# A change to a kernel

A Trainium2 kernel in raw Bass. Each change is traced through the code before it is run; then its result is given, and at the end why.

## The inputs

From the reference program:

~~~python
D_MODEL = 1024
BATCH = 1
SEQ = 512
DEPTH = 1
CHUNK = 64
EPS = 1e-6
NEG = -1e30
SWA_HEADS = 8
SWA_KV_HEADS = 2
SWA_HEAD_DIM = 64
SWA_WINDOW = 128
SWA_WINDOW_CHUNKS = SWA_WINDOW // CHUNK
MLA_HEADS = 8
MLA_Q_RANK = 256
MLA_KV_RANK = 128
MLA_NOPE_DIM = 64
MLA_ROPE_DIM = 32
MLA_V_DIM = 64
MLA_Q_BLOCK = 128
ROPE_THETA = 10000.0
SWA_Q_COLS = SWA_HEADS * SWA_HEAD_DIM
SWA_KV_COLS = SWA_KV_HEADS * SWA_HEAD_DIM
IN_COLS = SWA_Q_COLS + 2 * SWA_KV_COLS + MLA_Q_RANK + MLA_KV_RANK + MLA_ROPE_DIM
D_MIX = SWA_HEADS * SWA_HEAD_DIM + MLA_HEADS * MLA_V_DIM
PEER_HEADS = 8
PEER_N_KEYS = 128
PEER_N_EXPERTS = PEER_N_KEYS * PEER_N_KEYS
PEER_KEY_DIM = 128
PEER_TOPK = 16
PEER_TOKEN_BLOCK = 128
kernel_name = "hybrid_swa_mla_peer_adaln_block"
_drawn_inputs = setup_inputs
def setup_inputs(seed: int = 0) -> dict:
    key = jax.random.key(seed)
    ks = jax.random.split(key, 24)
    f32 = jnp.float32
    L = DEPTH
    def nrm(k, shape, scale):
        return jax.random.normal(k, shape, f32) * scale
    def gain(k, shape):
        return 1.0 + 0.05 * jax.random.normal(k, shape, f32)
    x = jax.random.normal(ks[0], (BATCH, SEQ, D_MODEL), f32)
    c = jax.random.normal(ks[1], (BATCH, D_MODEL), f32)
    positions = (jnp.arange(SEQ, dtype=jnp.int32)[None, :]
                 + jax.random.randint(ks[2], (BATCH, 1), 0, 1024, dtype=jnp.int32))
    return {
        'x': x,
        'c': c,
        'positions': positions,
        'w_ada': nrm(ks[3], (L, D_MODEL, 6 * D_MODEL), 0.5 * D_MODEL ** -0.5),
        'b_ada': nrm(ks[4], (L, 6 * D_MODEL), 0.02),
        'norm1_g': gain(ks[5], (L, D_MODEL)),
        'norm2_g': gain(ks[6], (L, D_MODEL)),
        'w_in': nrm(ks[7], (L, D_MODEL, IN_COLS), D_MODEL ** -0.5),
        'swa_q_norm': gain(ks[8], (L, SWA_HEAD_DIM)),
        'swa_k_norm': gain(ks[9], (L, SWA_HEAD_DIM)),
        'swa_sinks': nrm(ks[10], (L, SWA_HEADS), 1.0),
        'mla_q_a_norm': gain(ks[11], (L, MLA_Q_RANK)),
        'mla_kv_a_norm': gain(ks[12], (L, MLA_KV_RANK)),
        'mla_w_uq': nrm(ks[13], (L, MLA_Q_RANK, MLA_HEADS * (MLA_NOPE_DIM + MLA_ROPE_DIM)), MLA_Q_RANK ** -0.5),
        'mla_w_ukv': nrm(ks[14], (L, MLA_KV_RANK, MLA_HEADS * (MLA_NOPE_DIM + MLA_V_DIM)), MLA_KV_RANK ** -0.5),
        'mla_q_norm': gain(ks[15], (L, MLA_NOPE_DIM + MLA_ROPE_DIM)),
        'mla_k_norm': gain(ks[16], (L, MLA_NOPE_DIM + MLA_ROPE_DIM)),
        'w_out': nrm(ks[17], (L, D_MIX, D_MODEL), D_MIX ** -0.5),
        'peer_w_query': nrm(ks[18], (L, D_MODEL, PEER_HEADS * PEER_KEY_DIM), D_MODEL ** -0.5),
        'peer_sub_keys': nrm(ks[19], (L, PEER_HEADS, 2, PEER_N_KEYS, PEER_KEY_DIM // 2), (PEER_KEY_DIM // 2) ** -0.5),
        'peer_u': nrm(ks[20], (L, PEER_N_EXPERTS, D_MODEL), D_MODEL ** -0.5),
        'peer_v': nrm(ks[21], (L, PEER_N_EXPERTS, D_MODEL), PEER_HEADS ** -0.5),
    }
def setup_inputs(seed=0):
    import zlib
    import numpy as np
    out = dict(_drawn_inputs(seed))
    spreads = {}
    factors = {'norm1_g': 4.591,
     'swa_q_norm': 6.842,
     'swa_k_norm': 7.026,
     'mla_q_a_norm': 8.0,
     'mla_kv_a_norm': 4.289,
     'mla_q_norm': 8.0,
     'mla_k_norm': 8.0,
     'norm2_g': 5.47}
    for name, (base, spread) in spreads.items():
        noise = np.random.default_rng([zlib.crc32(name.encode()), seed]).standard_normal(out[name].shape)
        drawn = base * np.exp(spread * noise) if base else spread * noise
        out[name] = __import__('jax').numpy.asarray(drawn.astype(out[name].dtype))
    for name, factor in factors.items():
        out[name] = (out[name] * factor).astype(out[name].dtype)
    return out
~~~

## The kernel

This version passes the check below. Parts that the changes do not touch are left out, as marked.

~~~python
import concourse.bass as bass
from concourse import mybir
from concourse.alu_op_type import AluOpType as ALU
from contextlib import ExitStack
F32 = mybir.dt.float32
F32R = mybir.dt.float32r
I32 = mybir.dt.int32
U32 = mybir.dt.uint32
ACT = mybir.ActivationFunctionType
X = mybir.AxisListType.X
P = 128
D = 1024
T = 512
KD = D // P
TT = T // P
EPS = 1e-6
# ... lines 17 to 19 left out
MH, NOPE, ROPE, VD = 8, 64, 32, 64
QK = NOPE + ROPE
# ... lines 22 to 29 left out
PH, NK, KTOP, PD = 8, 128, 16, 64
NT = NK
HB = 4
CH = 512
# ... lines 34 to 37 left out
XR = P // XT
TD = ND * P - XT
SLOTS = PH * KTOP
SU = SLOTS + SLOTS // XR
S0, SEARCH, BUILD, GP, GB = 11, 17, P // (2 * HB), 16, 4
NROWS = 7
NC = KTOP // 2 * (KTOP + 1)
MASKED = 1e33
PW = 260
PI2_A, PI2_B, PI2_C = 6.28125, 0.0019350051879882812, 3.019916050e-07
ROUND = 12582912.0
# ... lines 49 to 55 stand in the diff
        def sem(name):
            return ctx.enter_context(nc.semaphore(name))
        BASE = 16512
        END = 229344
        def region(start, entries):
            out, at = [], start
            for name, shape, dt in entries:
                size = 4
                for s in shape[1:]:
                    size *= s
                out.append(nc.alloc_sbuf_tensor_at(name, shape, dt, offset=at))
# ... lines 67 to 77 stand in the diff
        (m_late,), _ = region(at0, [("m_late", [P, 2, 2 * MH, QK], F32)])
        (wlo0, whi0, wlo2), _ = region(at0, [("wlo0", [P, KD, CH], F32R), ("whi0", [P, KD, CH], F32R), ("wlo2", [P, KD, CH], F32R)])
        (oTlo,), _ = region(at1, [("oTlo", [P, KD, T], F32R)])
        (z, qkc, wuq, wukv, kvm, m2, distm, pb, qkT, g_swa, g_cq, g_ckv, g_mla, trig, posq,
         posqf, ss, rz, mss, mrz, nm, sm, rsm, sinks, freq, ropet), _ = region(at2, [
            ("z", [P, TT, IN_COLS], F32), ("qkc", [P, 2, 4, T], F32),
            ("wuq", [P, 2, MH * QK], F32), ("wukv", [P, MH * (NOPE + VD)], F32),
# ... lines 85 to 91 stand in the diff
            ("freq", [P, ROPE // 2], F32), ("ropet", [P, 3, 2 * MH, ROPE // 2], F32)])
        def heads(tt):
            return m2[:, tt, :, :] if tt < 2 else m_late[:, tt - 2, :, :]
# ... lines 95 to 111 left out
        (qpT,), _ = region(at1, [("qpT", [P, PH, T], F32)])
        (h2hi, h2lo), at3 = region(at2, [("h2hi", [P, KD, T], F32R), ("h2lo", [P, KD, T], F32R)])
        (y_more,), _ = region(at2, [("y_more", [P, D], F32)])
        (h2T,), at_h = region(at3, [("h2T", [P, KD, T], F32)])
        (skT, rstd2), at_h = region(at_h, [("skT", [P, PH, NK], F32), ("rstd2", [P, T], F32)])
# ... lines 117 to 123 stand in the diff
            ("sixf", [P, 2, PH, KTOP], F32), ("best", [P, PH, KTOP], F32), ("bi", [P, PH, KTOP], U32),
            ("bia", [P, 2, PH, KTOP], U32), ("qr", [P, 2, PH, KTOP], F32), ("IJW", [P, 3, PH, KTOP], F32),
            ("eW", [P, PH, KTOP], F32), ("eS", [P, PH], F32), ("eR", [P, PH], F32)])
        (eq,), at_q = region(at_t, [("eq", [P, 2, PH, KTOP, KTOP], F32)])
# ... lines 128 to 141 left out
        row_res, _ = region(BASE, [(f"row_res{b}", [P, D], F32) for b in range(4)])
# ... lines 143 to 153 left out
        ps = ctx.enter_context(nc.psum_tensor("ps", [P, 8, 512], F32))
        ada_ps = ps[:, 7, 0:6 * KD]
# ... lines 156 to 160 left out
        keys = nc.dram_tensor("keys", (TT, P, 2 * PH * NK), F32).ap()
        x_in = sem("x_in")
        c_in = sem("c_in")
        small_in = sem("small_in")
        up_in = sem("up_in")
        chunk_in = [sem(f"chunk_in{i}") for i in range(6)]
        chunk_used = [sem(f"chunk_used{i}") for i in range(6)]
        acc_done = sem("acc_done")
        const = sem("const")
# ... lines 170 to 178 stand in the diff
        z_sb = sem("z_sb")
        z_stat = sem("z_stat")
# ... lines 181 to 187 left out
        zq_sb = sem("zq_sb")
# ... lines 189 to 197 left out
        m_ready = sem("m_ready")
        mt_ps = sem("mt_ps")
        mt_sb = sem("mt_sb")
# ... lines 201 to 238 left out
        s_out = [sem(f"s_out{b}") for b in range(2)]
# ... lines 240 to 251 left out
        row_in = [sem(f"row_in{b}") for b in range(NROWS)]
# ... lines 253 to 271 left out
        dve_step = sem("dve_step")
# ... lines 273 to 275 left out
        chunks, slot, place, uses = [], [], {}, [0] * 6
        for kind, j, at in (("ada", 2, 0), ("ada", 3, 1), ("ada", 0, 3), ("ada", 1, 4), ("in", 1, 2), ("in", 2, 0), ("in", 0, 1),
                            ("ada", 4, 3), ("ada", 5, 4), ("ada", 8, 3), ("ada", 9, 4), ("out", 0, 2), ("out", 1, 0),
                            ("ada", 6, 5), ("ada", 7, 5), ("query", 0, 2), ("query", 1, 0), ("ada", 10, 5), ("ada", 11, 5)):
            place[kind, j] = len(chunks)
            chunks.append((kind, weights_of[kind], j, min(CH, weights_of[kind].shape[1] - j * CH)))
# ... lines 282 to 295 stand in the diff
        def heads_of(kind):
            return 2 if kind == "s" else 1
# ... lines 298 to 313 left out
        build_at = {p: S0 + (p - 1) * (SEARCH + BUILD) + SEARCH for p in range(1, TT)}
# ... lines 315 to 322 left out
        row_step = []
# ... lines 324 to 328 left out
        more_at = tail_at + 5 + (SU - SLOTS) // 3
        row_step = row_step[:SLOTS] + [tail_at + 2 + j // 3 for j in range(SU - SLOTS)] + \
# ... lines 331 to 349 left out
        def _(sp):
            def load_chunk(n):
                at, before = slot[n]
                if before:
                    sp.wait_ge(chunk_used[at], before)
                _, w, j, cols = chunks[n]
                sp.dma_start(chunk(n)[:, :, 0:cols],
                             w[:, j * CH:j * CH + cols].rearrange("(k p) n -> p k n", p=P)).then_inc(chunk_in[at], 16)
            sp.dma_start(cT[:], c).then_inc(c_in, 16)
            sp.dma_start(res[:], xT).then_inc(x_in, 16)
# ... lines 360 to 363 left out
            sp.wait_ge(mt_ps, 4 * TT)
            load_chunk(place["out", 1])
            sp.wait_ge(o_sb, NU)
            for n in range(place["ada", 6], place["ada", 10]):
                load_chunk(n)
            sp.wait_ge(mix_ps, KD)
            sp.dma_start(skT[:], sub_keys).then_inc(sk_in, 16)
            def load_tile(m):
                if 3 <= m < NT + 3:
                    sp.wait_ge(*low_done(m - 3))
                elif m >= NT + 3:
                    sp.wait_ge(v_lo, m - NT - 2)
                src = u_tiles[m] if m < NT else v_tiles[m - NT]
                sp.dma_start(raw[m % 3][:], src).then_inc(t_in[m % 3], 16)
# ... lines 378 to 380 left out
            load_chunk(place["ada", 11])
            load_tile(2)
            sp.wait_ge(x1_ready, KD)
# ... lines 384 to 390 stand in the diff
                sp.dma_start(gates[p - 1, :, part_, :], stage[:, part_, :]).then_inc(g_out, 16)
            def load_weights(n):
                if n >= 4:
                    sp.wait_ge(c_mul, n - 3)
                if n % GB == 0:
                    b = n // GB
                    sp.dma_start(gate[b % 2][:], gates[:, :, n:n + GB, :].rearrange("a p i t -> p a i t")).then_inc(gate_in[b % 2], 16)
                sp.wait_ge(a_out[n % 2], 16 * (n // 2 + 2))
                sp.dma_start(act_in[n % 4][:], gelus[n]).then_inc(act_back[n % 4], 16)
            for m in range(3, NT + 2):
                load_tile(m)
                for p in range(1, TT):
                    if m == search_at[p - 1] + 10:
                        sp.wait_ge(s_free, p)
                        sp.wait_ge(s_out[p % 2], 16 * ((p + 1) // 2))
                        sp.dma_start(s[:].rearrange("p a n -> p (a n)"), keys[p]).then_inc(s_in, 16)
# ... lines 407 to 409 left out
                if m == build_at[TT - 1] + 6:
                    sp.wait_ge(more_ready, 1)
                    sp.dma_start(more[0], Ef[P - XT:P, :]).then_inc(more_out, 16)
                    sp.dma_start(more[1], IJW[P - XT:P, 2, :, :].rearrange("p h k -> p (h k)")).then_inc(more_out, 16)
                if m == build_at[TT - 1] + 8:
                    sp.wait_ge(more_out, 32)
                    sp.dma_start(E2[:].bitcast(F32), more[0].rearrange("t (r k) -> (t r) k", r=XR)).then_inc(more_in, 16)
                    sp.dma_start(wg[:, SLOTS:SU], more[1].rearrange("t (r k) -> (t r) k", r=XR)).then_inc(more_in, 16)
                if m == tail_at + 4:
                    sp.wait_ge(oh_used, NGROUPS + 2)
                    sp.wait_ge(g_out, 16 * GP * (ND - 1))
# ... lines 421 to 427 left out
            sp.wait_ge(row_used, 2 * SU)
            sp.dma_start(res[:], x1).then_inc(x1_in, 16)
            for d in range(KD):
                sp.wait_ge(y_sb, d + 1)
                sp.dma_start(outT[d], res[:, d, :]).then_inc(out_done, 16)
# ... lines 433 to 439 stand in the diff
            nc.gpsimd.memset(ident[:], 0.0).then_inc(pool_step, 1)
            pool.wait_ge(pool_step, 1)
            nc.gpsimd.affine_select(out=ident[:], in_=ident[:], compare_op=ALU.not_equal, fill=1.0, base=0,
                                    pattern=[[-1, P]], channel_multiplier=1).then_inc(const, 1)
            def sum_squares(out, squares, ready, done, count):
                for k in range(1, count):
# ... lines 446 to 448 left out
                    nc.gpsimd.tensor_tensor(out, squares[:, 0, :] if k == 1 else out, squares[:, k, :], ALU.add).then_inc(done, 1)
            sum_squares(rstd1, hT, sq1, sq1_sum, KD)
            for tt in range(TT):
# ... lines 452 to 455 left out
                nc.gpsimd.tensor_copy(mk[:, :, NOPE:QK],
                                      z[:, tt, Z_KR:Z_KR + ROPE].unsqueeze(1).to_broadcast([P, MH, ROPE])).then_inc(m_built, 1)
# ... lines 458 to 461 left out
            def gather(g):
# ... lines 463 to 466 left out
                if g >= NROWS:
                    pool.wait_ge(row_used, g - NROWS + 1)
# ... lines 469 to 471 left out
                at = E[:, slot_:slot_ + 1] if slot_ < SLOTS else E2[:, slot_ - SLOTS:slot_ - SLOTS + 1]
                nc.gpsimd.indirect_dma_start(rows[g % NROWS], None, table,
                                             bass.IndirectOffsetOnAxis(ap=at, axis=0)).then_inc(row_in[g % NROWS], 16)
            g = 0
# ... lines 476 to 482 stand in the diff
                gather(g)
                g += 1
        @block.scalar
        def _(act):
            steps = [0]
            def settled(ins):
                steps[0] += 1
                ins.then_inc(act_step, 1)
                act.wait_ge(act_step, steps[0])
            act.sem_inc(gelu_done, 1)
            act.sem_inc(g_sb, 2)
            for b in range(2):
                act.sem_inc(a_out[b], 16)
            act.dma_start(b_cols[:], b_ada).then_inc(small_in, 16)
            act.dma_start(g1[:], norm1_g).then_inc(small_in, 16)
            act.dma_start(g2[:], norm2_g).then_inc(small_in, 16)
            act.dma_start(posq[:], position_cols).then_inc(small_in, 16)
            act.dma_start(g_swa[:, 0, :], swa_q_norm.partition_broadcast(P)).then_inc(small_in, 16)
# ... lines 501 to 516 stand in the diff
            act.dma_start(wuq[:], mla_w_uq.rearrange("(k p) n -> p k n", p=P)).then_inc(up_in, 16)
            act.dma_start(wukv[:], mla_w_ukv).then_inc(up_in, 16)
            def copy_z(n, tt):
                q = z_order.index(n) * TT + tt
                cols = chunks[place["in", n]][3]
# ... lines 522 to 526 left out
                nc.scalar.activation(dst, src, ACT.Copy).then_inc(z_sb, 1)
# ... lines 528 to 545 left out
            nc.scalar.activation(rz[:, :, SH:12], rz[:, :, SH:12], ACT.Sqrt).then_inc(z_sd, 1)
            copy_z(0, 0)
            square_queries(0)
            for tt in range(TT):
                act.wait_ge(zt_ps, tt + 1)
                nc.scalar.activation(kcT[:, :, tt * P:(tt + 1) * P], ps[:, tt, :].rearrange("p (g t) -> p g t", g=4),
                                     ACT.Copy).then_inc(zt_sb, 1)
            def copy_projections(tt):
# ... lines 554 to 556 left out
                nc.scalar.activation(mq[:, 512:768], ps[:, 1, 0:256], ACT.Copy).then_inc(up_sb, 1)
                act.wait_ge(up_ps, 2 * tt + 2)
                nc.scalar.activation(kvm[:, tt, :], ps[:, 2:4, :].rearrange("p a b -> p (a b)"), ACT.Copy).then_inc(up_sb, 1)
# ... lines 560 to 562 left out
            def root_heads(tt):
                act.wait_ge(m_var, tt + 1)
                nc.scalar.activation(mrz[:], mrz[:], ACT.Sqrt).then_inc(m_sd, 1)
            def copy_heads(tt):
# ... lines 567 to 573 stand in the diff
                                     ACT.Copy).then_inc(zq_sb, 1)
            def root_queries(tt):
                act.wait_ge(z_var, 2 + tt)
                nc.scalar.activation(rz[:, tt, 0:SH], rz[:, tt, 0:SH], ACT.Sqrt).then_inc(z_sd, 1)
# ... lines 578 to 588 left out
            root_heads(1)
            act.wait_ge(chunk_used[0], 2)
            copy_projections(2)
# ... lines 592 to 607 stand in the diff
            def exponentials(u):
                kind, b, _, _ = units[u]
                act.wait_ge(biased, u + 1)
# ... lines 611 to 621 left out
            def copy_pt(u):
                kind, b, _, _ = units[u]
# ... lines 624 to 627 left out
                nc.scalar.activation(pt[:, u % 2, slots_, :], ps[:, 4 + u % 2, :].rearrange("p (s q) -> p s q", q=P)[:, slots_, :],
                                     ACT.Copy).then_inc(pt_sb, 1)
            exponentials(0)
            whi, n = parts["out", 0][0], place["out", 0]
            for u in range(NU):
# ... lines 633 to 635 left out
                if u == 16:
                    act.wait_ge(chunk_in[slot[n][0]], 16 * (slot[n][1] + 1))
                    act.wait_ge(chunk_used[1], uses[1])
# ... lines 639 to 644 left out
                if 24 <= u < 24 + KD // 2:
                    nc.scalar.activation(oThi[:, u - 24, :], oT[:, u - 24, :], ACT.Copy).then_inc(o_hi, 1)
            def high_w(key):
                n = place[key]
                act.wait_ge(chunk_in[slot[n][0]], 16 * (slot[n][1] + 1))
                nc.scalar.activation(parts[key][0][:], chunk(n), ACT.Copy).then_inc(w_hi, 1)
            act.wait_ge(o_sb, NU)
# ... lines 652 to 657 stand in the diff
                if k == 4:
                    high_w(("query", 0))
            act.wait_ge(ms2, 1)
            nc.scalar.activation(rstd2[:], ps[:, 5, :], ACT.Sqrt, bias=eps[:], scale=1.0 / D).then_inc(sd2, 1)
            for k in range(KD):
                act.wait_ge(h2_scaled, k + 1)
                nc.scalar.activation(h2hi[:, k, :], h2T[:, k, :], ACT.Identity,
# ... lines 665 to 670 stand in the diff
            def high(m):
                act.wait_ge(t_in[m % 3], 16 * (m // 3 + 1))
# ... lines 673 to 676 left out
                nc.scalar.activation(hi[m % 3][:], raw[m % 3][:], ACT.Copy).then_inc(t_hi, 1)
            act.wait_ge(const, 3)
            act.wait_ge(chunk_used[5], uses[5])
# ... lines 680 to 688 stand in the diff
                last.then_inc(s_copied, 1)
                if p == 0:
# ... lines 691 to 693 left out
            act.sem_inc(gelu_done, 1)
            def gelu(n):
                act.wait_ge(a_ps, n + 1)
                act.wait_ge(a_out[n % 2], 16 * (n // 2 + 1))
                nc.scalar.activation(act_out[n % 2][:], ps[:, DOT_BANKS[n % 2], 0:TD], ACT.Gelu).then_inc(gelu_done, 1)
                act.wait_ge(gelu_done, n + 3)
                act.dma_start(gelus[n], act_out[n % 2][:]).then_inc(a_out[n % 2], 16)
            def weigh_one_hot(p, i, half):
# ... lines 702 to 705 left out
                for t in range(HB):
                    col = (2 * i + half) * HB + t
                    last = nc.scalar.activation(ohW[half][:, t, :], eqI[:, half, t, :], ACT.Copy, scale=wS[:, col:col + 1])
                last.then_inc(ohw_ready, 1)
            def copy_gates(p, i, half):
                q, col = group(p, i, half), (2 * i + half) * HB
                act.wait_ge(oh_used, q + 3)
                nc.scalar.activation(stage[:, :, col:col + HB],
                                     ps[:, 2 + half, :].rearrange("p (t i) -> p i t", t=HB), ACT.Copy).then_inc(g_sb, 1)
# ... lines 715 to 717 left out
            def high_c(n):
# ... lines 719 to 721 left out
                nc.scalar.activation(chi[n % 4][:], cf[n % 2][:], ACT.Copy).then_inc(c_hi, 1)
            high(2)
            for n in range(NT):
                if n >= 1:
                    high(n + 2)
                if n in building:
                    p, i = building[n]
# ... lines 729 to 734 stand in the diff
                        copy_gates(p, i, half)
                    continue
                if n >= NT - 3:
                    high_c(n - (NT - 3))
                gelu(n)
# ... lines 740 to 746 stand in the diff
                if n + 2 < NT:
                    high(NT + n + 2)
# ... lines 749 to 751 left out
        def _(pe):
            def arrived(n):
                at, before = slot[n]
                pe.wait_ge(chunk_in[at], 16 * (before + 1))
            def modulation(j):
                order = prepared.index(j)
# ... lines 758 to 786 stand in the diff
                if tt == 0:
                    arrived(at)
# ... lines 789 to 792 left out
                cols = chunks[at][3]
# ... lines 794 to 801 left out
                if tt == TT - 1:
                    pe.wait_ge(z_ps, q + 1)
                    pe.sem_inc(chunk_used[slot[at][0]], 1)
# ... lines 805 to 814 left out
            def turn_queries(tt):
                pe.wait_ge(zqn_ready, tt + 1)
                if tt == 0:
                    pe.wait_ge(up_sb, 2 * TT)
                for g in range(SG):
                    last = nc.tensor.transpose(ps[:, tt, g * P:(g + 1) * P], z[:, tt, g * P:(g + 1) * P], ident[:])
                last.then_inc(zq_ps, 1)
            pe.wait_ge(up_in, 32)
            pe.wait_ge(zt_sb, TT)
            def project(tt):
                cols = slice(tt * P, (tt + 1) * P)
# ... lines 826 to 837 left out
            def turn_heads(tt):
                pe.wait_ge(m_ready, tt + 1)
                for f in range(4):
                    if 4 * tt + f >= 2:
                        pe.wait_ge(mt_sb, 4 * tt + f - 1)
                    for h in range(4):
                        last = nc.tensor.transpose(ps[0:QK, 4 + f % 2, h * P:(h + 1) * P], heads(tt)[:, 4 * f + h, :], ident[:])
                    last.then_inc(mt_ps, 1)
            project(0)
            z_tile(0, 1)
            project(1)
            z_tile(0, 2)
# ... lines 850 to 866 stand in the diff
                tiles = key_tiles(kind, b)
                keys_ = slice(tiles[0] * P, (b + 1) * P)
# ... lines 869 to 878 left out
            def transposes(u):
                kind, b, _, _ = units[u]
# ... lines 881 to 887 left out
            def values(u):
# ... lines 889 to 893 left out
                for slot, j, _, kb in pt_slots(kind, b):
# ... lines 895 to 898 left out
                        v0 = sub * (NOPE + VD) + NOPE
                        v = kvm[:, kb, v0:v0 + VD]
# ... lines 901 to 908 stand in the diff
                transposes(u)
                if u >= 1:
# ... lines 911 to 982 left out
            def turn_tokens(part, done):
# ... lines 984 to 988 left out
                for k in range(KD):
                    cols = slice(k * P, (k + 1) * P)
                    last = nc.tensor.transpose(x_tok[:, cols], part[:, cols], ident[:])
                last.then_inc(x_tok_ready, 1)
            def dot(n):
# ... lines 994 to 996 left out
                for k in range(KD):
                    cols = slice(k * P, (k + 1) * P)
# ... lines 999 to 1030 left out
            def mix(n):
# ... lines 1032 to 1036 left out
                for d in (1, 2, 3, 6, 7, 4, 5, 0) if n == 0 else range(KD):
# ... lines 1038 to 1043 left out
                    cols = slice(d * P, (d + 1) * P)
# ... lines 1045 to 1053 left out
            for d in range(KD):
                cols = slice(d * P, (d + 1) * P)
# ... lines 1056 to 1061 left out
                if d == 0:
                    pe.wait_ge(row_used, 2 * SU)
                    pe.wait_ge(spread_ready, 1)
                nc.tensor.transpose(ps[:, d, ND * P:T], y_tok[:, cols], ident[:])
                nc.tensor.matmul(ps[:, d, TD:ND * P], y_more[:, cols], spread[:], start=True, stop=True).then_inc(y_ps, 1)
        @block.vector
        def _(dve):
            steps = [0]
            def settled(ins):
                steps[0] += 1
                ins.then_inc(dve_step, 1)
                dve.wait_ge(dve_step, steps[0])
            tt_ = nc.vector.tensor_tensor
# ... lines 1075 to 1077 left out
            def modulate(j):
                n = place["ada", j]
                order = prepared.index(j)
                at, before = slot[n]
                dve.wait_ge(chunk_in[at], 16 * (before + 1))
                if order >= 2:
                    dve.wait_ge(ada_done, ada_order.index(prepared[order - 2]) + 1)
                sums = acc(j)
                settled(nc.vector.tensor_scalar(sums, chunk(n)[:, 0, :], cT[:, 0:1], None, ALU.mult))
                for k in range(1, KD):
                    settled(nc.vector.scalar_tensor_tensor(out=sums, in0=chunk(n)[:, k, :], scalar=cT[:, k:k + 1],
                                                           in1=sums, op0=ALU.mult, op1=ALU.add))
                dve.sem_inc(chunk_used[at], 1)
                dve.sem_inc(acc_done, 1)
# ... lines 1092 to 1117 stand in the diff
            settled(nc.vector.tensor_copy(posqf[:], posq[:]))
            for sc in range(2):
                settled(tt_(ang[:, :, sc, :], posqf[:].unsqueeze(2).to_broadcast([P, TT, ROPE // 2]),
                            freq[:].unsqueeze(1).to_broadcast([P, TT, ROPE // 2]), ALU.mult))
# ... lines 1122 to 1132 left out
            for b in range(TT):
# ... lines 1134 to 1136 left out
                settled(nc.vector.scalar_tensor_tensor(out=distm[:, b, k0:256], in0=distm[:, b, k0:256], scalar=-1.0,
                                                       in1=distm[:, b, k0:256], op0=ALU.mult, op1=ALU.max))
                if b:
# ... lines 1140 to 1146 stand in the diff
                nc.vector.tensor_reduce(ss[:, tt, SH:10], zsq_k[:, tt, :].rearrange("p (h d) -> p h d", d=SD), X, ALU.add)
            dve.wait_ge(z_stat, 2 * TT)
            nc.vector.tensor_scalar(rz[:, :, 10:11], ss[:, :, 10:11], 1.0 / QRANK, EPS, ALU.mult, ALU.add)
            settled(nc.vector.tensor_scalar(rz[:, :, 11:12], ss[:, :, 11:12], 1.0 / KVRANK, EPS, ALU.mult, ALU.add))
            nc.vector.tensor_scalar(rz[:, :, SH:10], ss[:, :, SH:10], 1.0 / SD, EPS, ALU.mult, ALU.add).then_inc(z_var, 1)
# ... lines 1152 to 1162 left out
            def sum_queries(tt):
                dve.wait_ge(zq_stat, tt + 1)
                nc.vector.tensor_reduce(ss[:, tt, 0:SH], zsq_q.rearrange("p (h d) -> p h d", d=SD), X, ALU.add).then_inc(zq_summed, 1)
                dve.wait_ge(zq_summed, tt + 1)
                nc.vector.tensor_scalar(rz[:, tt, 0:SH], ss[:, tt, 0:SH], 1.0 / SD, EPS, ALU.mult, ALU.add).then_inc(z_var, 1)
            dve.wait_ge(trig_ready, 1)
            def rope(tt):
# ... lines 1170 to 1182 left out
                tt_(x2, t2, t0, ALU.add).then_inc(m_roped, 1)
            def sum_heads(tt):
                dve.wait_ge(m_sq, tt + 1)
                settled(nc.vector.tensor_reduce(mss[:], msq, X, ALU.add))
                nc.vector.tensor_scalar(mrz[:], mss[:], 1.0 / QK, EPS, ALU.mult, ALU.add).then_inc(m_var, 1)
            def norm_heads(tt):
# ... lines 1189 to 1196 stand in the diff
                zh = z[:, tt, 0:Z_K].rearrange("p (h d) -> p h d", d=SD)
                tt_(zh, zh, rz[:, tt, 0:SH].unsqueeze(2).to_broadcast([P, SH, SD]), ALU.mult).then_inc(zqn_ready, 1)
# ... lines 1199 to 1218 left out
            def bias_and_max(u):
# ... lines 1220 to 1224 left out
                if kind == "s":
# ... lines 1226 to 1232 left out
                    nc.vector.tensor_reduce(nm[:, u % 4, :], pb[:, u % 4, :, k0:257], X, ALU.max, negate=True).then_inc(biased, 1)
# ... lines 1234 to 1236 left out
            def scale_probs(u):
                kind, b, _, _ = units[u]
# ... lines 1239 to 1246 left out
            def copy_out(u):
                kind, b, sub, j0 = units[u]
                dve.wait_ge(o_ps, u + 1)
                cols = slice(b * P, (b + 1) * P)
                if kind == "s":
                    ins = nc.vector.tensor_copy(oT[:, 2 * sub + j0 // 2, cols], ps[:, 3 * (u % 2) + 3, 0:P])
                else:
# ... lines 1254 to 1263 stand in the diff
                    bias_and_max(u + 1)
                scale_probs(u)
# ... lines 1266 to 1268 left out
            copy_out(NU - 1)
            def low_w(key, count):
# ... lines 1271 to 1276 stand in the diff
            low_w(("out", 0), 1)
            low_w(("out", 1), 2)
            modulate(6)
            for m in range(KD):
                dve.wait_ge(mix_ps, m + 1)
                nc.vector.scalar_tensor_tensor(out=res[:, m, :], in0=ps[:, m % 4, :], scalar=ada[:, 2 * KD + m:2 * KD + m + 1],
                                               in1=res[:, m, :], op0=ALU.mult, op1=ALU.add).then_inc(x1_ready, 1)
# ... lines 1284 to 1289 left out
            def low_h2(k):
                dve.wait_ge(h2_hi, k + 1)
                nc.vector.scalar_tensor_tensor(out=h2lo[:, k, :], in0=h2T[:, k, :],
                                               scalar=ada[:, 3 * KD + k:3 * KD + k + 1],
                                               in1=h2hi[:, k, :].bitcast(F32), op0=ALU.add, op1=ALU.subtract).then_inc(h2_split, 1)
# ... lines 1295 to 1304 left out
            dve.sem_inc(ada_read, 1)
# ... lines 1306 to 1379 left out
            def one_hot(p, i, half):
                q, col = group(p, i, half), (2 * i + half) * HB
# ... lines 1382 to 1487 left out
            for d in range(KD):
                dve.wait_ge(y_ps, NT - 2 + d + 1)
                nc.vector.scalar_tensor_tensor(out=res[:, d, :], in0=ps[:, d, :], scalar=ada[:, 5 * KD + d:5 * KD + d + 1],
                                               in1=res[:, d, :], op0=ALU.mult, op1=ALU.add).then_inc(y_sb, 1)
def kernel(**inputs):
# ... lines 1493 to 1496 left out
    def cols(v):
        return np.ascontiguousarray(v.reshape(-1, P).T)
    sent = {
# ... lines 1500 to 1502 left out
        "position_cols": cols(a["positions"][0]),
        "w_ada": a["w_ada"][0], "b_ada": cols(a["b_ada"][0]),
        "norm1_g": cols(a["norm1_g"][0]), "norm2_g": cols(a["norm2_g"][0]),
        "w_in": a["w_in"][0],
# ... lines 1507 to 1513 stand in the diff
        "u_rows": a["peer_u"][0],
        "v_tiles": a["peer_v"][0].reshape(NT, P, D),
    }
    sent = {n: np.ascontiguousarray(v) for n, v in sent.items()}
# ... lines 1518 to 1524 left out
~~~

## The check

Each version is built for the chip and then run in the instruction-level simulator with its race detector on. The run must end, and the outputs must be finite and agree with the reference within bounds. A version can fail by a data race, a semaphore race, a deadlock, NaN or inf, wrong values, a read of memory that it has not written, or a refusal by the build. The simulator fills memory that was never written with NaN and refuses most reads of bytes that still belong to an earlier tile.

## Change 1, to the kernel above

~~~diff
--- before.py
+++ after.py
@@ -49,7 +49,7 @@
 def slope(h):
     return 2.0 ** (-8.0 * (h + 1) / SH)
 def build(nc, xT, c, positions, position_cols, w_ada, b_ada, norm1_g, norm2_g, w_in, swa_q_norm, swa_k_norm,
-          swa_sinks, mla_q_a_norm, mla_kv_a_norm, mla_w_uq, mla_w_ukv, mla_q_norm, mla_k_norm,
+          swa_sinks, mla_q_a_norm, mla_kv_a_norm, mla_w_uq, mla_w_ukv, mla_norms,
           w_out, peer_w_query, sub_keys, u_tiles, u_rows, v_tiles, outT):
     ctx = ExitStack()
     with ctx:
@@ -67,11 +67,11 @@
                 at += (size + 31) // 32 * 32
             assert at <= END, (name, at - END)
             return out, at
-        (res, ident, ones, iota, cT, b_cols, ada, g1, g2, gs, eps), at0 = region(BASE, [
+        (res, ident, ones, iota, cT, b_cols, ada, g1, g2, gs, eps, spent), at0 = region(BASE, [
             ("res", [P, KD, T], F32),
             ("ident", [P, P], F32), ("ones", [P, P], F32), ("iota", [P, P], F32),
             ("cT", [P, KD], F32), ("b_cols", [P, 6 * KD], F32), ("ada", [P, 6 * KD], F32),
-            ("g1", [P, KD], F32), ("g2", [P, KD], F32), ("gs", [P, KD], F32), ("eps", [P, 1], F32)])
+            ("g1", [P, KD], F32), ("g2", [P, KD], F32), ("gs", [P, KD], F32), ("eps", [P, 1], F32), ("spent", [P, 3], F32)])
         ring, at1 = region(at0, [(f"ring{i}", [P, KD, CH], F32) for i in range(3)])
         (hT,), at2 = region(at1, [("hT", [P, KD, T], F32)])
         (oT,), _ = region(at1, [("oT", [P, KD, T], F32)])
@@ -85,7 +85,7 @@
             ("kvm", [P, TT, MH * (NOPE + VD)], F32), ("m2", [P, 2, 2 * MH, QK], F32),
             ("distm", [P, TT, 256], F32), ("pb", [P, 4, 2, PW], F32), ("qkT", [P, 2 * MH, T], F32),
             ("g_swa", [P, SH + SKV, SD], F32), ("g_cq", [P, QRANK], F32), ("g_ckv", [P, KVRANK], F32),
-            ("g_mla", [P, 2, QK], F32), ("trig", [P, TT, 2, ROPE // 2], F32), ("posq", [P, TT], I32),
+            ("g_mla", [P, 2], F32), ("trig", [P, TT, 2, ROPE // 2], F32), ("posq", [P, TT], I32),
             ("posqf", [P, TT], F32), ("ss", [P, TT, 12], F32), ("rz", [P, TT, 12], F32),
             ("mss", [P, 2 * MH], F32), ("mrz", [P, 2 * MH], F32), ("nm", [P, 4, 2], F32),
             ("sm", [P, 4, 2], F32), ("rsm", [P, 4, 2], F32), ("sinks", [P, SH], F32),
@@ -117,7 +117,8 @@
         (whi1,), _ = region(at_h, [("whi1", [P, KD, CH], F32R)])
         (oThi,), _ = region(at2, [("oThi", [P, KD, T], F32R)])
         (sout0, sout1), at_h = region(at_h, [("sout0", [P, 2 * PH, NK], F32), ("sout1", [P, 2 * PH, NK], F32)])
-        sout = (sout0, sout1)
+        (sout2,), _ = region(at0, [("sout2", [P, 2 * PH, NK], F32)])
+        sout = (None, sout1, sout0, sout2)
         (accs_late,), at_a = region(at_h, [("accs_late", [P, 2, CH], F32)])
         (s, sv, six, sixf, best, bi, bia, qr, IJW, eW, eS, eR), at_t = region(at3, [
             ("s", [P, 2 * PH, NK], F32), ("sv", [P, 2, PH, KTOP], F32), ("six", [P, 2, PH, KTOP], U32),
@@ -170,9 +171,13 @@
         sq1 = sem("sq1")
         sq1_sum = sem("sq1_sum")
         ms1 = sem("ms1")
+        eps_ready = sem("eps_ready")
         sd1 = sem("sd1")
         ada_done = sem("ada_done")
         ada_read = sem("ada_read")
+        ada_row = sem("ada_row")
+        ada_row_sb = sem("ada_row_sb")
+        shift_ready = sem("shift_ready")
         h_scaled = sem("h_scaled")
         h_ready = sem("h_ready")
         z_ps = sem("z_ps")
@@ -282,14 +287,21 @@
             slot.append((at, uses[at]))
             uses[at] += 1
         ada_order = [j for kind, _, j, _ in chunks if kind == "ada"]
-        direct = [ada_order[1]]
+        direct = [ada_order[1], ada_order[3]]
         prepared = [j for j in ada_order if j not in direct]
         def acc(j):
             return (accs_late if j in (6, 7, 10, 11) else accs)[:, prepared.index(j) % 2, :]
+        def ada_at(col):
+            return ps[:, 3, col:col + 1] if col < KD else ada_ps[:, col:col + 1]
+        def row_ps(j):
+            return ps[0:1, 4 + direct.index(j), :]
+        def ada_rows(j):
+            at = T * (1 + direct.index(j))
+            return pb[:].rearrange("p a j k -> p (a j k)")[0:1, at:at + CH]
         def chunk(n):
             at = slot[n][0]
             return ring[at][:] if at < 3 else spare[at - 3]
-        NSMALL = 12
+        NSMALL = 11
         units = [("s", b, kv, j) for b in range(TT) for kv in range(SKV) for j in (0, 2)] + \
                 [("m", b, h, 0) for b in range(TT) for h in range(MH)]
         NU = len(units)
@@ -384,7 +396,7 @@
             sp.dma_start(x1, res[:]).then_inc(x1_out, 16)
             for p in range(1, TT):
                 sp.wait_ge(s_copied, p + 1)
-                sp.dma_start(keys[p], sout[p % 2][:].rearrange("p a n -> p (a n)")).then_inc(s_out[p % 2], 16)
+                sp.dma_start(keys[p], sout[p][:].rearrange("p a n -> p (a n)")).then_inc(s_out[p % 2], 16)
             def send_gates(p, part):
                 sp.wait_ge(g_sb, p * 2 * BUILD + 2)
                 part_ = slice(part * (NT // GP), (part + 1) * (NT // GP))
@@ -433,7 +445,7 @@
             sp.wait_ge(out_done, 16 * KD)
         @block.gpsimd
         def _(pool):
-            nc.gpsimd.memset(eps[:], EPS)
+            nc.gpsimd.memset(eps[:], EPS).then_inc(eps_ready, 1)
             nc.gpsimd.memset(ones[:], 1.0).then_inc(const, 1)
             nc.gpsimd.iota(iota[:], pattern=[[1, P]], base=0, channel_multiplier=0,
                            allow_small_or_imprecise_dtypes=True).then_inc(const, 1)
@@ -476,7 +488,8 @@
             for m in range(NT):
                 if m not in own_low:
                     low_u(m)
-                while g < 2 * SU and (row_step[g - NROWS] <= m - 2 if g >= NROWS else m >= S0 + 3 + g):
+                most = g + (1 if m < build_at[1] else 3)
+                while g < min(2 * SU, most) and (row_step[g - NROWS] <= m - 2 if g >= NROWS else m >= S0 + 3 + g):
                     gather(g)
                     g += 1
             while g < 2 * SU:
@@ -501,16 +514,21 @@
             act.dma_start(g_swa[:, SH, :], swa_k_norm.partition_broadcast(P)).then_inc(small_in, 16)
             act.dma_start(g_cq[:], mla_q_a_norm.partition_broadcast(P)).then_inc(small_in, 16)
             act.dma_start(g_ckv[:], mla_kv_a_norm.partition_broadcast(P)).then_inc(small_in, 16)
-            act.dma_start(g_mla[:, 0, :], mla_q_norm.partition_broadcast(P)).then_inc(small_in, 16)
-            act.dma_start(g_mla[:, 1, :], mla_k_norm.partition_broadcast(P)).then_inc(small_in, 16)
+            act.dma_start(g_mla[0:QK, :], mla_norms).then_inc(small_in, 16)
             act.dma_start(sinks[:], swa_sinks.partition_broadcast(P)).then_inc(small_in, 16)
             act.dma_start(posk_i, positions.partition_broadcast(P)).then_inc(small_in, 16)
+            act.wait_ge(eps_ready, 1)
+            nc.scalar.activation(spent[:, 0:1], eps[:], ACT.Sqrt)
             act.wait_ge(x_in, 16)
             for k in range(KD):
                 nc.scalar.activation(hT[:, k, :], res[:, k, :], ACT.Square).then_inc(sq1, 1)
             act.wait_ge(const, 1)
             act.wait_ge(ms1, 1)
             nc.scalar.activation(rstd1, ps[:, 6, :], ACT.Sqrt, bias=eps[:], scale=1.0 / D).then_inc(sd1, 1)
+            for j in direct:
+                act.wait_ge(ada_row, direct.index(j) + 1)
+                nc.scalar.activation(ada_rows(j), row_ps(j), ACT.Copy).then_inc(ada_row_sb, 1)
+            act.wait_ge(shift_ready, 1)
             for k in range(KD):
                 act.wait_ge(h_scaled, k + 1)
                 nc.scalar.activation(hT[:, k, :], hT[:, k, :], ACT.Identity, bias=ada[:, k:k + 1]).then_inc(h_ready, 1)
@@ -567,7 +585,8 @@
                 for f in range(4):
                     act.wait_ge(mt_ps, 4 * tt + f + 1)
                     nc.scalar.activation(qkT[0:QK, 4 * f:4 * f + 4, tt * P:(tt + 1) * P],
-                                         ps[0:QK, 4 + f % 2, :].rearrange("p (h t) -> p h t", h=4), ACT.Copy).then_inc(mt_sb, 1)
+                                         ps[0:QK, 4 + f % 2, :].rearrange("p (h t) -> p h t", h=4), ACT.Copy,
+                                         scale=g_mla[0:QK, 0:1] if f < 2 else 1.0).then_inc(mt_sb, 1)
             def copy_queries(tt):
                 act.wait_ge(zq_ps, tt + 1)
                 nc.scalar.activation(qTs[:, :, tt * P:(tt + 1) * P], ps[:, tt, :].rearrange("p (g t) -> p g t", g=SG),
@@ -592,16 +611,17 @@
             root_queries(2)
             copy_heads(0)
             copy_projections(3)
+            copy_heads(1)
             square_heads(2)
             root_heads(2)
             copy_z(0, 3)
             square_queries(3)
             square_heads(3)
-            copy_heads(1)
-            for tt in range(3):
+            for tt in range(2):
                 copy_queries(tt)
             root_queries(3)
             root_heads(3)
+            copy_queries(2)
             copy_heads(2)
             copy_queries(3)
             copy_heads(3)
@@ -652,6 +672,7 @@
             for k in range(KD // 2, KD):
                 nc.scalar.activation(oThi[:, k, :], oT[:, k, :], ACT.Copy).then_inc(o_hi, 1)
             high_w(("out", 1))
+            nc.scalar.activation(spent[:, 1:2], eps[:], ACT.Sqrt)
             for k in range(KD):
                 act.wait_ge(x1_ready, k + 1)
                 nc.scalar.activation(h2T[:, k, :], res[:, k, :], ACT.Square).then_inc(sq2, 1)
@@ -665,6 +686,7 @@
                                      bias=ada[:, 3 * KD + k:3 * KD + k + 1])\
                     .then_inc(h2_hi, 1)
             high_w(("query", 1))
+            nc.scalar.activation(spent[:, 2:3], eps[:], ACT.Gelu)
             for h in range(PH):
                 act.wait_ge(qp_ps, h + 1)
                 nc.scalar.activation(qpT[:, h, :], ps[:, h % 4, :], ACT.Copy).then_inc(qp_sb, 1)
@@ -680,9 +702,7 @@
             act.wait_ge(h2_split, KD)
             for p in range(TT):
                 act.wait_ge(key_ps, p + 1)
-                if p == 3:
-                    act.wait_ge(s_out[1], 16)
-                to = s if p == 0 else sout[p % 2]
+                to = s if p == 0 else sout[p]
                 for f in range(4):
                     last = nc.scalar.activation(to[:, 4 * f:4 * f + 4, :],
                                                 ps[:, 4 * (1 - p % 2) + f, :].rearrange("p (a n) -> p a n", n=NK), ACT.Copy)
@@ -729,6 +749,8 @@
                     for half in range(2):
                         weigh_one_hot(p, i, half)
                     gelu(n)
+                    if i == 0 and p == 1:
+                        act.wait_ge(s_out[1], 32)
                     if i == 0 and p >= 2:
                         act.wait_ge(g_out, 16 * GP * (p - 1))
                     for half in range(2):
@@ -740,7 +762,7 @@
                 for p in range(TT):
                     if n == search_at[p] + (9 if p == 0 else 14):
                         weights(p)
-                if n == more_at:
+                if n == more_at + 1:
                     act.wait_ge(row_used, SU)
                     nc.scalar.activation(cc[:], aa[:], ACT.Gelu).then_inc(aa_gelu, 1)
             for n in range(NT):
@@ -758,29 +780,34 @@
                 pe.wait_ge(acc_done, order + 1)
                 for q in range(CH // P):
                     col = j * (CH // P) + q
-                    last = nc.tensor.matmul(ada_ps[:, col:col + 1], acc(j)[:, q * P:(q + 1) * P],
+                    last = nc.tensor.matmul(ada_at(col), acc(j)[:, q * P:(q + 1) * P],
                                             ones[:, 0:1], start=True, stop=True)
                 last.then_inc(ada_done, 1)
-            def modulation_direct(j):
+            def modulation_row(j):
                 n = place["ada", j]
                 arrived(n)
+                for k in range(KD):
+                    last = nc.tensor.matmul(row_ps(j), cT[:, k:k + 1], chunk(n)[:, k, :], start=(k == 0), stop=(k == KD - 1))
+                last.then_inc(ada_row, 1)
+            def modulation_turned(j):
+                pe.wait_ge(ada_row_sb, direct.index(j) + 1)
                 for q in range(CH // P):
                     col = j * (CH // P) + q
-                    for k in range(KD):
-                        last = nc.tensor.matmul(ada_ps[:, col:col + 1], chunk(n)[:, k, q * P:(q + 1) * P], cT[:, k:k + 1],
-                                                start=(k == 0), stop=(k == KD - 1))
+                    last = nc.tensor.matmul(ada_at(col), ada_rows(j)[:, q * P:(q + 1) * P], ones[0:1, 0:1],
+                                            start=True, stop=True)
                 last.then_inc(ada_done, 1)
-                pe.wait_ge(ada_done, ada_order.index(j) + 1)
-                pe.sem_inc(chunk_used[slot[n][0]], 1)
+                pe.sem_inc(chunk_used[slot[place["ada", j]][0]], 1)
             pe.sem_inc(oh_used, 2)
             pe.wait_ge(const, 3)
             pe.wait_ge(c_in, 16)
-            modulation(ada_order[0])
             pe.wait_ge(sq1_sum, KD - 1)
             nc.tensor.matmul(ps[:, 6, :], ones[:], rstd1, start=True, stop=True).then_inc(ms1, 1)
-            modulation_direct(ada_order[1])
+            modulation_row(ada_order[1])
+            modulation(ada_order[0])
+            modulation_turned(ada_order[1])
+            modulation_row(ada_order[3])
             modulation(ada_order[2])
-            modulation(ada_order[3])
+            modulation_turned(ada_order[3])
             def z_tile(n, tt):
                 at = place["in", n]
                 q = z_order.index(n) * TT + tt
@@ -850,17 +877,12 @@
             project(2)
             turn_heads(0)
             project(3)
+            turn_heads(1)
             z_tile(0, 3)
-            turn_heads(1)
-            for tt in range(3):
-                turn_queries(tt)
-            turn_heads(2)
-            turn_queries(3)
-            turn_heads(3)
-            pe.wait_ge(mt_sb, 4 * TT)
-            pe.wait_ge(zq_sb, TT)
             def scores(u):
                 kind, b, sub, j0 = units[u]
+                if u == 0:
+                    pe.wait_ge(zq_sb, 2)
                 if u >= 3:
                     pe.wait_ge(exp_done, u - 2)
                 q = slice(b * P, (b + 1) * P)
@@ -901,8 +923,15 @@
                     last = nc.tensor.matmul(ps[64 * half:64 * half + 64, 3 * (u % 2) + 3, 0:P], v, pt[:, u % 2, slot, :],
                                             start=(kb == tiles[0]), stop=(kb == tiles[-1]))
                 last.then_inc(o_ps, 1)
+            for tt in range(3):
+                turn_queries(tt)
+            turn_heads(2)
             scores(0)
             scores(1)
+            turn_queries(3)
+            turn_heads(3)
+            pe.wait_ge(mt_sb, 4 * TT)
+            pe.wait_ge(zq_sb, TT)
             for u in range(NU):
                 if u + 2 < NU:
                     scores(u + 2)
@@ -1092,26 +1121,27 @@
             def modulation(piece, chunks_done):
                 dve.wait_ge(ada_done, chunks_done)
                 cols = slice(piece * KD, (piece + 1) * KD)
-                settled(tt_(ada[:, cols], ada_ps[:, cols], b_cols[:, cols], ALU.add))
+                settled(tt_(ada[:, cols], ps[:, 3, cols] if piece == 0 else ada_ps[:, cols], b_cols[:, cols], ALU.add))
             dve.wait_ge(c_in, 16)
             modulate(prepared[0])
             reverse(rstd1, sd1)
-            for j in prepared[1:3]:
-                modulate(j)
+            modulate(prepared[1])
             dve.wait_ge(small_in, 16 * NSMALL)
-            modulation(1, 4)
+            modulation(1, 2)
             settled(nc.vector.scalar_tensor_tensor(out=gs[:], in0=ada[:, KD:2 * KD], scalar=1.0, in1=g1[:],
                                                    op0=ALU.add, op1=ALU.mult))
-            modulation(0, 4)
             for k in range(KD):
                 nc.vector.scalar_tensor_tensor(out=hT[:, k, :], in0=res[:, k, :], scalar=gs[:, k:k + 1], in1=rstd1,
                                                op0=ALU.mult, op1=ALU.mult).then_inc(h_scaled, 1)
+                if k == 5:
+                    modulation(0, 4)
+                    dve.sem_inc(shift_ready, 1)
             for f in range(ROPE // 2):
                 last = nc.vector.memset(freq[:, f:f + 1], ROPE_THETA ** (-2.0 * f / ROPE))
             settled(last)
-            tt_(g_mla[:, 0, :], g_mla[:, 0, :], g_mla[:, 1, :], ALU.mult)
+            tt_(g_mla[0:QK, 0:1], g_mla[0:QK, 0:1], g_mla[0:QK, 1:2], ALU.mult)
             settled(tt_(g_swa[:, 0, :], g_swa[:, 0, :], g_swa[:, SH, :], ALU.mult))
-            nc.vector.tensor_scalar(g_mla[:, 0, :], g_mla[:, 0, :], QK ** -0.5, None, ALU.mult)
+            settled(nc.vector.tensor_scalar(g_mla[0:QK, 0:1], g_mla[0:QK, 0:1], QK ** -0.5, None, ALU.mult))
             settled(nc.vector.tensor_scalar(g_swa[:, 0, :], g_swa[:, 0, :], SD ** -0.5, None, ALU.mult))
             nc.vector.tensor_copy(g_swa[:, 1:SKV, :], g_swa[:, 0, :].unsqueeze(1).to_broadcast([P, SKV - 1, SD]))
             nc.vector.tensor_copy(posk, posk_i)
@@ -1140,7 +1170,7 @@
                     nc.vector.memset(distm[0:64, b, 0:64], MASKED)
                     nc.vector.memset(distm[64:128, b, 0:128], MASKED)
                 settled(nc.vector.memset(distm[0:64, b, 192:256], MASKED))
-            for j in prepared[3:7]:
+            for j in prepared[2:6]:
                 modulate(j)
             for tt in range(TT):
                 dve.wait_ge(z_stat, tt + 1)
@@ -1189,8 +1219,7 @@
                 dve.wait_ge(m_sd, tt + 1)
                 m = heads(tt)
                 settled(nc.vector.reciprocal(mrz[:], mrz[:]))
-                settled(tt_(m, m, mrz[:].unsqueeze(2).to_broadcast([P, 2 * MH, QK]), ALU.mult))
-                tt_(m[:, 0:MH, :], m[:, 0:MH, :], g_mla[:, 0, :].unsqueeze(1).to_broadcast([P, MH, QK]), ALU.mult).then_inc(m_ready, 1)
+                tt_(m, m, mrz[:].unsqueeze(2).to_broadcast([P, 2 * MH, QK]), ALU.mult).then_inc(m_ready, 1)
             def norm_queries(tt):
                 dve.wait_ge(z_sd, 2 + tt)
                 settled(nc.vector.reciprocal(rz[:, tt, 0:SH], rz[:, tt, 0:SH]))
@@ -1254,10 +1283,6 @@
                     rows = slice(64 * (sub % 2), 64 * (sub % 2) + 64)
                     ins = nc.vector.tensor_copy(oT[rows, 4 + sub // 2, cols], ps[rows, 3 * (u % 2) + 3, 0:P])
                 ins.then_inc(o_sb, 1)
-            for piece in (2, 4):
-                modulation(piece, 8)
-            settled(nc.vector.scalar_tensor_tensor(out=gs[:], in0=ada[:, 4 * KD:5 * KD], scalar=1.0, in1=g2[:],
-                                                   op0=ALU.add, op1=ALU.mult))
             bias_and_max(0)
             for u in range(NU):
                 if u + 1 < NU:
@@ -1271,6 +1296,10 @@
                 dve.wait_ge(w_hi, count)
                 whi, wlo = parts[key]
                 tt_(wlo[:], chunk(place[key]), whi[:].bitcast(F32), ALU.subtract).then_inc(w_split, 1)
+            for piece in (2, 4):
+                modulation(piece, 8)
+            settled(nc.vector.scalar_tensor_tensor(out=gs[:], in0=ada[:, 4 * KD:5 * KD], scalar=1.0, in1=g2[:],
+                                                   op0=ALU.add, op1=ALU.mult))
             for k in range(KD):
                 dve.wait_ge(o_hi, k + 1)
                 tt_(oTlo[:, k, :], oT[:, k, :], oThi[:, k, :].bitcast(F32), ALU.subtract).then_inc(o_split, 1)
@@ -1507,7 +1536,7 @@
         "swa_q_norm": a["swa_q_norm"][0], "swa_k_norm": a["swa_k_norm"][0], "swa_sinks": a["swa_sinks"][0],
         "mla_q_a_norm": a["mla_q_a_norm"][0], "mla_kv_a_norm": a["mla_kv_a_norm"][0],
         "mla_w_uq": a["mla_w_uq"][0], "mla_w_ukv": a["mla_w_ukv"][0],
-        "mla_q_norm": a["mla_q_norm"][0], "mla_k_norm": a["mla_k_norm"][0],
+        "mla_norms": np.stack([a["mla_q_norm"][0], a["mla_k_norm"][0]], 1),
         "w_out": a["w_out"][0], "peer_w_query": a["peer_w_query"][0],
         "sub_keys": a["peer_sub_keys"][0].transpose(1, 3, 0, 2).reshape(P, PH, NK),
         "u_tiles": a["peer_u"][0].reshape(NT, P, KD, P).transpose(0, 3, 2, 1).reshape(NT, P, D),
~~~

### Trace

**Step 1. The diff in order.**
- `build` and host: two MLA gains become one `mla_norms` [96, 2].
- Layout: `spent` [P, 3] is added before `at0`; `g_mla` shrinks to [P, 2]; `sout2` lies at `at0`; `sout` becomes `(None, sout1, sout0, sout2)`.
- Semaphores `eps_ready`, `ada_row`, `ada_row_sb`, `shift_ready` are new.
- `direct` gets two entries; `ada_at`, `row_ps`, `ada_rows` use PSUM banks 3, 4, 5 and part of `pb`; `NSMALL` becomes 11.
- SP: key stores read `sout[p]`.
- Pool: `eps_ready` increment and a cap on gathers per trip.
- ACT: table warm-ups, row copies, scaled `copy_heads`, reordered copies, the removed `s_out[1] >= 16` wait, a new `s_out[1] >= 32` wait, `more_at + 1`.
- PE: row modulation with a turn, reordered transposes and early scores.
- DVE: shift added at `k == 5`, `g_mla` on 96 partitions, slices of `prepared`, a shorter `norm_heads`, pieces 2 and 4 moved.

**Step 2. Small inputs.** One of the two gain DMAs goes, so 12 becomes 11, and `dve.wait_ge(small_in, 16 * NSMALL)` waits for the whole total. `np.stack(..., 1)` gives [96, 2], which matches `g_mla[0:QK, :]`. The count agrees.

**Step 3. Space.** `spent` costs 32 padded bytes; `g_mla` falls from 768 to 32 bytes in its region. The growth elsewhere is 32 bytes. `sout2` is 16·128·4 = 8192 bytes inside the 16384 bytes that start at `at0`.

**Step 4. Modulation rows.** `ada_order` starts 2, 3, 0, 1, so `direct` is [3, 1] and `prepared` is [2, 0, 4, 5, 8, 9, 6, 7, 10, 11]. `modulation_row(3)` contracts 128 rows into one row of bank 4 with `start` only at k = 0. ACT copies it to `pb` elements 512 to 1023; `modulation_row(1)` uses bank 5 and elements 1024 to 1535. `pb` has 4·2·260 = 2080 elements, so both fit. The turn has K = 1, `ones[0:1, 0:1]` as moving operand and 128 output partitions, which gives one column as required. What else views `pb` is left out in part.

**Step 5. Can the banks collide there?** DVE reads piece 1 from bank 7 after `ada_done >= 2`. Meanwhile PE computes chunks 0 and 1, whose columns 0 to 7 go to bank 3 through `ada_at`. ACT reads bank 4 while PE fills bank 5. These are distinct banks. DVE reads bank 3 only after `ada_done >= 4`, and `shift_ready` releases ACT's bias after the settled add. PE's z work is held by `h_ready`, so this closes.

**Step 6. Does that start deadlock?** ACT does `sd1`, then waits for `ada_row` 1 and 2. PE issues `ms1` before either row. Its `modulation(0)` needs `acc_done` 2, which DVE gives after `reverse(rstd1, sd1)`, already supplied. `modulation_turned(1)` needs only ACT's second copy. DVE waits at k = 5 for four completions, none needing `h_ready`. There is no cycle. `prepared[2:6]` is 4, 5, 8, 9, which gives `ada_done` 8 for the moved pieces.

**Step 7. MLA gain.** The product and the `QK ** -0.5` multiplication are both on `g_mla[0:QK, 0:1]`, with settled instructions after them. `m_ready`, then `mt_ps`, carry that order to ACT. Groups f = 0, 1 hold heads 0 to 7, the queries, and their transposed partition is the feature, so the [96, 1] scale is the same factor.

**Step 8. Early scores.** `turn_queries` 0 to 2 write banks 0 to 2. `scores(0)` waits for `zq_sb >= 2`, and ACT copies queries 0 and 1 before `root_queries(3)`. Then `turn_heads(2)` needs `mt_sb` up to 10, given by ACT's `copy_heads(2)`, after `copy_queries(2)`, whose transpose PE has already issued. PE and ACT follow matching orders in the printed lines. The score banks and the `z_tile` bank are left out.

**Step 9. Gather cap.** It limits gathers to one per trip before trip 11 + 17 = 28, then three. Most of `row_step` is left out, so whether DVE can outrun Pool cannot be computed.

**Step 10. Key stores.** SP runs, for p = 1, 2, 3, `sp.wait_ge(s_copied, p + 1)` and then `sp.dma_start(keys[p], ...).then_inc(s_out[p % 2], 16)`. Stores 1 and 3 both count on `s_out[1]`; store 2 counts on `s_out[0]`. Before the change ACT held p = 3 with `act.wait_ge(s_out[1], 16)`. Hence `s_copied` 4, and store 3, came only after store 1 had posted all 16. That wait also protected the reuse of `sout1`, which the third buffer makes unnecessary. Did it have a second duty?

**Step 11. The reader of the count.** In the later tile loop SP does, for p = 1, `sp.wait_ge(s_out[p % 2], 16 * ((p + 1) // 2))`, which is `s_out[1] >= 16`, and then loads `keys[1]` into `s`. By then SP has issued stores 1, 2 and 3, since the store loop stands earlier in its program. ACT now copies p = 2 and p = 3 without waiting for store 1, so stores 1 and 3 can be in flight together.

The Trainium skill's DMA page states that up to 16 engines post +1 each, that completion is not FIFO per issuing engine, and that two DMAs in flight on one semaphore let the earlier threshold pass before the earlier DMA has landed. By the count alone, for example, 10 increments from store 1 and 6 from store 3 satisfy 16 while parts of `keys[1]` are unwritten.

**Step 12. Does another wait repair the order?** `s_free >= 1` comes from the search side and does not concern store 1. `s_copied >= 4` says only that ACT has filled `sout2`. The new `act.wait_ge(s_out[1], 32)` is on ACT, in building for p = 1 at `i == 0`, after the search that needs this load; it orders nothing before SP's wait. Being on the same SP queue does not order completions either. The p = 3 wait is for 32, the total, and is sound; p = 2 has `s_out[0]` alone. By these waits alone, the p = 1 wait stays ambiguous.

**Step 13. Remaining additions.** The `spent` activations write separate columns that nothing printed reads; `eps_ready` orders the first. `sout2` shares bytes with ring 0, whose query use comes before `key_ps`; later tenants there are partly left out, and the new 32 wait appears meant for `stage`.

**Step 14. Weighing.** The modulation, gain and score changes close on the printed lines. The certain structural fault is `s_out[1] >= 16`: by the waits traced above, increments of stores 1 and 3 can both meet it, because the removed ACT wait was what separated them. If so, a stale read of `keys[1]` is its possible consequence, but the ambiguous wait is met first. The forecast is a semaphore race. The unseen gather pacing and overlay lines are lesser risks.

Verdict before the run: it fails with a semaphore race (chance of passing: 9 in 100).

### Result

The version passed the check. It also gave the right result on a Trainium2 chip.

## Why change 1 passed

A near version failed with a data race:

~~~text
PsumBankConflict: PSUM bank conflict (core 0): DVE READ(ps) and the earlier PE WRITE(ps) both use PSUM bank 7, partitions 0-31, and nothing orders them: the earlier instruction is PE instruction #29 and engine DVE is only synchronized with PE instructions through #17.
Prior Instruction I-5848 :  PE Matmult out=[dt.float32@ps_set+3587:[[4096, 128], [1, 1]]] in=[dt.float32@ones_51_set:[[128, 128], [1, 1]], dt.float32@m2_76_set+1920:[[3072, 128], [1, 128]]] start_tensor_calc=True stop_tensor_calc=True tile_size=(128, 128) tile_position=(0, 0)  update:S[ada_done]++1
[cut]
~~~

From that version to this one:

~~~diff
--- before.py
+++ after.py
@@ -292,4 +292,6 @@
         def acc(j):
             return (accs_late if j in (6, 7, 10, 11) else accs)[:, prepared.index(j) % 2, :]
+        def ada_at(col):
+            return ps[:, 3, col:col + 1] if col < KD else ada_ps[:, col:col + 1]
         def row_ps(j):
             return ps[0:1, 4 + direct.index(j), :]
@@ -779,5 +781,5 @@
                 for q in range(CH // P):
                     col = j * (CH // P) + q
-                    last = nc.tensor.matmul(ada_ps[:, col:col + 1], acc(j)[:, q * P:(q + 1) * P],
+                    last = nc.tensor.matmul(ada_at(col), acc(j)[:, q * P:(q + 1) * P],
                                             ones[:, 0:1], start=True, stop=True)
                 last.then_inc(ada_done, 1)
@@ -792,5 +794,5 @@
                 for q in range(CH // P):
                     col = j * (CH // P) + q
-                    last = nc.tensor.matmul(ada_ps[:, col:col + 1], ada_rows(j)[:, q * P:(q + 1) * P], ones[0:1, 0:1],
+                    last = nc.tensor.matmul(ada_at(col), ada_rows(j)[:, q * P:(q + 1) * P], ones[0:1, 0:1],
                                             start=True, stop=True)
                 last.then_inc(ada_done, 1)
@@ -1120,5 +1122,5 @@
                 dve.wait_ge(ada_done, chunks_done)
                 cols = slice(piece * KD, (piece + 1) * KD)
-                settled(tt_(ada[:, cols], ada_ps[:, cols], b_cols[:, cols], ALU.add))
+                settled(tt_(ada[:, cols], ps[:, 3, cols] if piece == 0 else ada_ps[:, cols], b_cols[:, cols], ALU.add))
             dve.wait_ge(c_in, 16)
             modulate(prepared[0])
~~~

The passing version keeps piece 0 out of the bank that DVE reads for piece 1. `modulation(1, 2)` reads `ada_ps[:, cols]`, bank 7, once `ada_done` reaches 2. PE is not held there: it goes on to `modulation_row(ada_order[3])` and `modulation(ada_order[2])`, chunk 0.

The near run shows the collision. Offset 3587 is 7·512 + 3, column 3 of bank 7, the last column of chunk 0. The PE count agrees: 1 matmul for `ms1`, 8 for a row, 4 for `modulation(2)` and 4 for the turn make 17, where `ada_done` reaches 2; 8 more for the second row and 4 for chunk 0 make 29. The message names #29 against synchronization through #17.

`ada_at` sends columns below `KD` to `ps[:, 3, ...]`, both PE writers use it, and DVE reads `ps[:, 3, cols]` for piece 0 only after `modulation(0, 4)` has seen four completions. The rule, from the message and the Trainium skill's PSUM page, is that two engines must be ordered per bank and quadrant even for different columns.

The run reported nothing on `s_out[1]`. Likely the waits in `load_tile` explain this: at m = 10 SP first waits for `low_done(7)`, which follows ACT's `t_in` wait for tile 7, a load that SP issued after stores 1 and 3; no run shows this.

The trace in hindsight. Step 11 decided the verdict: "The certain structural fault is `s_out[1] >= 16`", as step 14 put it. It did not follow the waits in `load_tile`, and called certain what the run did not report. The rule itself stands: stores 1 and 3 both increment `s_out[1]`, and the removed ACT wait had kept them apart; but before SP loads `keys[1]`, the waits in `load_tile` reach tile loads that SP issued after both stores on the same 16 engines, and by the DMA page each engine's increment lands only after that engine's earlier writes. With that order the page and the silent checker do not disagree.

The right result on the chip does not prove the order. The printed code did show that the load comes much later, at `m == search_at[p - 1] + 10`, after `s_free` and several tile loads with their waits, so ranking the fault as certain was too strong.

Step 5 had the riskiest place right, and closed it with the right banks. One clause there is false, without harm: ACT does not read bank 4 while PE fills bank 5, because `modulation_turned(ada_order[1])` waits for `ada_row_sb` 1, the end of that read, before PE starts the second row. Step 14 then passed over the place in one clause. Step 13's guess that the wait for 32 is meant for `stage` fits its place just before `copy_gates`, which writes `stage`, but the line that places `stage` in memory is left out.

To carry over. When a change lets a consumer read part of a PSUM result early, list what PE writes next and check that it waits for that read or falls in another bank or quadrant, not merely other columns. Before calling a wait on a shared DMA semaphore ambiguous, follow every wait that its engine passes first, those for later loads of the same queue included.
